# A change to a kernel

A Trainium2 kernel in Tile. Each change is traced through the code before it is run; then its result is given, and at the end why.

## The inputs

From the reference program:

~~~python
D_MODEL = 1024
BATCH = 1
SEQ = 256
DEPTH = 1
HEAD_DIM = 64
RWKV_HEADS = 12
RWKV_WIDTH = RWKV_HEADS * HEAD_DIM
DECAY_LORA = 64
ICLR_LORA = 64
GATE_LORA = 128
ATTN_GROUPS = ((128, 1), (512, 4), (2048, 16))
HEADS_PER_GROUP = 4
ATTN_HEADS = HEADS_PER_GROUP * len(ATTN_GROUPS)
ATTN_WIDTH = ATTN_HEADS * HEAD_DIM
ATTN_OUT_WIDTH = HEADS_PER_GROUP * HEAD_DIM
ATTN_BLOCK = 128
ROPE_THETA = 10000.0
D_FF = -(-8 * D_MODEL // (3 * 256)) * 256
SHIFT_WIDTH = 3 * RWKV_WIDTH + DECAY_LORA + ICLR_LORA + GATE_LORA
IN_WIDTH = SHIFT_WIDTH + 3 * ATTN_WIDTH + 2 * D_MODEL
NORM_EPS = 1e-6
GN_EPS = 64e-5
DEPTH_2 = 2
N_META = 16
BLOCK = 128
N_PAD = BLOCK - N_META
FOX_HEADS = 8
FOX_HEAD_DIM = D_MODEL // 16
FOX_WIDTH = FOX_HEADS * FOX_HEAD_DIM
GLA_HEADS = 4
GLA_WIDTH = D_MODEL // 2
GLA_DV = GLA_WIDTH // GLA_HEADS
GLA_DK = GLA_DV // 2
GLA_KWIDTH = GLA_HEADS * GLA_DK
GLA_GATE_RANK = 16
GLA_GATE_TEMP = 16.0
D_FF_2 = ((8 * D_MODEL // 3 + 127) // 128) * 128
def setup_inputs(seed=0):
    out = dict(first_inputs(seed))
    for name, value in second_inputs(seed + 1).items():
        if name != "x":
            out[name + "_2"] = value
    return out
def setup_inputs(seed=0):
    import zlib
    import numpy as np
    out = dict(_drawn_inputs(seed))
    spreads = {}
    factors = {'w2': 8.0,
     'lnx_b': 4.845,
     'g_gla_out_2': 11.777,
     'g_post_ffn1_2': 3.055,
     'g_pre_ffn2_2': 4.045,
     'g_post_ffn2_2': 5.836,
     'b_f_2': 46.968,
     'g_post_mix_2': 3.161}
    for name, (base, spread) in spreads.items():
        noise = np.random.default_rng([zlib.crc32(name.encode()), seed]).standard_normal(out[name].shape)
        drawn = base * np.exp(spread * noise) if base else spread * noise
        out[name] = __import__('jax').numpy.asarray(drawn.astype(out[name].dtype))
    for name, factor in factors.items():
        out[name] = (out[name] * factor).astype(out[name].dtype)
    return out
~~~

## The kernel

This version passes the check below. Parts that the changes do not touch are left out, as marked.

~~~python
import numpy as np
from contextlib import ExitStack
import concourse.bass as bass
import concourse.tile as tile
from concourse import mybir
from concourse.masks import make_identity
F32 = mybir.dt.float32
F32R = mybir.dt.float32r
AF = mybir.ActivationFunctionType
ALU = mybir.AluOpType
AX = mybir.AxisListType
PSUM = bass.MemoryType.PSUM
P = 128
D = 1024
KT = 8
DFF = 2816
FT = 22
EPS = 1e-6
NM = 16
class Net:
    def __init__(self, tc, I, O):
        self.tc, self.nc, self.I, self.O = tc, tc.nc, I, O
        self.n = 0
        self.set_, self.set_load, self.set_users = None, None, []
        self.bg = None
    def dbg(self, name, ap):
        pass
    def nm(self, s):
        self.n += 1
        return f"{s}_{self.n}"
    def setup(self, ctx):
        tc, nc = self.tc, self.nc
        self.cp = ctx.enter_context(tc.tile_pool(name="const", bufs=1))
        self.wp = ctx.enter_context(tc.tile_pool(name="wts", bufs=1))
        self.gp = ctx.enter_context(tc.tile_pool(name="glob", bufs=1))
        self.pp = ctx.enter_context(tc.tile_pool(name="ps", bufs=1, space=PSUM))
        self.ident = self.cp.tile([P, P], F32, name="ident")
        make_identity(nc, self.ident)
        self.ones = self.cp.tile([P, P], F32, name="ones")
        nc.vector.memset(self.ones, 1.0)
        self.h = self.cp.tile([P, KT, 272], F32, name="h")
        cv = self.cp.tile([P, 3], F32, name="cv")
        self.eps, self.pln2, self.gne = [cv[:, i:i + 1] for i in range(3)]
        for t_, v in ((self.eps, EPS), (self.pln2, float(10.0 * np.log(2.0))), (self.gne, 64e-5)):
            nc.vector.memset(t_, v)
    def ev(self, shape=(P, 272), dt=F32, tag="ev", bufs=8):
        return self.gp.tile(list(shape), dt, tag=tag, name=self.nm(tag), bufs=bufs)
    def big(self, shape, dt=F32):
        return self.sp.tile(list(shape), dt, tag="big", name=self.nm("big"), bufs=7)
    def xt(self, T):
        return self.gp.tile([P, KT, T], F32R, tag="x", name=self.nm("x"), bufs=2)
    def psmm(self, shape=(P, 512)):
        return self.pp.tile(list(shape), F32, tag="mm", name=self.nm("mm"), bufs=4)
    def psx(self, shape=(P, 512)):
        return self.pp.tile(list(shape), F32, tag="px", name=self.nm("px"), bufs=4)
    def wload(self, src, k, c):
        raw = self.wp.tile([P, k, c], F32, tag="raw", name=self.nm("raw"), bufs=3)
        self.nc.sync.dma_start(raw, src)
        return raw
    def wsplit(self, raw, k, c0, c=P):
        hi = self.wp.tile([P, k, c], F32R, tag="whi", name=self.nm("whi"), bufs=4)
        lo = self.wp.tile([P, k, c], F32R, tag="wlo", name=self.nm("wlo"), bufs=4)
        r = raw[:, :, c0:c0 + c]
        self.nc.scalar.activation(hi, r, AF.Copy)
        self.nc.vector.tensor_tensor(lo, r, hi.bitcast(F32), op=ALU.subtract)
        return hi, lo
    def wview(self, w, k0, k, c0, c):
        return w[k0 * P:(k0 + k) * P, c0:c0 + c].rearrange("(k p) n -> p k n", p=P)
    def mm3(self, ps, w, x, ks, first, last, kx0=0, t0=0, T=None):
        hi, lo = w
        n = len(ks)
        for i, k in enumerate(ks):
            xh, xl = x(kx0 + k)
            if T is not None:
                xh, xl = xh[:, t0:t0 + T], xl[:, t0:t0 + T]
            m = self.nc.tensor.matmul
            m(ps, hi[:, k, :], xh, start=first and i == 0, stop=False)
            m(ps, hi[:, k, :], xl, start=False, stop=False)
            m(ps, lo[:, k, :], xh, start=False, stop=last and i == n - 1)
    def load_x(self, x):
        nc = self.nc
        xt = self.gp.tile([P, 2, D], F32, tag="fgb", name="xtok", bufs=1)
        nc.sync.dma_start(xt, x.rearrange("(a p) d -> p a d", p=P))
        for k in range(KT):
            p_ = self.psx((P, 256))
            for a in range(2):
                nc.tensor.transpose(p_[:, a * P:(a + 1) * P], xt[:, a, k * P:(k + 1) * P], self.ident)
            nc.vector.tensor_copy(self.h[:, k, NM:], p_)
    def load_meta(self):
        nc = self.nc
        mt = self.wp.tile([16, D], F32, tag="raw", name="mt", bufs=3)
        nc.gpsimd.dma_start(mt, self.I["meta_tokens_2"])
        p_ = self.psx((P, P))
        for k in range(KT):
            nc.tensor.transpose(p_[:, k * 16:(k + 1) * 16], mt[:, k * P:(k + 1) * P], self.ident[:16, :16])
        nc.vector.tensor_copy(self.h[:, :, :NM], p_.rearrange("p (k t) -> p k t", k=KT))
    def proj(self, w, x, c0, n, T, t0, out):
        m = 0
        while m < n:
            c = min(2, n - m)
            raw = self.wload(self.wview(w, 0, KT, c0 + m * P, c * P), KT, c * P)
            for s in range(c):
                p_ = self.psmm((P, T))
                self.mm3(p_, self.wsplit(raw, KT, s * P), x, range(KT), True, True, t0=t0, T=T)
                out(m + s, p_)
            m += c
            if self.bg is not None:
                next(self.bg, None)
    def rstd(self, ss_ps, T, scale=1.0 / D, bias=None, out=None):
        nc = self.nc
        r = self.gp.tile([P, T], F32, tag="rstd", name=self.nm("rstd"), bufs=2) if out is None else out
        self.act(r, ss_ps, AF.Ln, bias=self.eps if bias is None else bias, scale=scale)
        self.act(r, r, AF.Exp, scale=-0.5)
        return r
    def act(self, out, in_, func, **kw):
        tc, nc = self.tc, self.nc
        name = {AF.Exp: "natural_log_exp_and_others", AF.Ln: "natural_log_exp_and_others",
                AF.Silu: "silu_and_others", AF.Sigmoid: "sigmoid_and_others"}.get(func)
        if name is None:
            assert func == AF.Tanh
            name = self.set_ if self.set_ in ("silu_and_others", "sigmoid_and_others") else "silu_and_others"
        dep = mybir.DependencyInfo(mybir.DependencyClass.NoSync, mybir.DependencyReason.DATA)
        if name != self.set_:
            ld = nc.scalar.preload_act_table_set(name).ins
            for i in self.set_users + ([self.set_load] if self.set_load is not None else []):
                tc.add_manual_dep(ld, i.name, dep, reason="table")
            self.set_, self.set_load, self.set_users = name, ld, []
        i = nc.scalar.activation(out, in_, func, **kw).ins
        tc.add_manual_dep(i, self.set_load.name, dep, reason="table")
        self.set_users.append(i)
    def prenorm(self, h, g, T):
        nc = self.nc
        xh, xl = self.xt(T), self.xt(T)
        acc = self.ev((P, T), tag="acc", bufs=2)
        for k in range(KT):
            self.prenorm_k(h, g, T, k, xh, xl, acc)
        return self.prenorm_end(xh, xl, acc, T)
    def to_next(self, g, h, T, f, row=None):
        nc = self.nc
        st = []
        def after(k):
            if k == 0:
                st.extend([self.xt(T + (2 if row is not None else 0)) for _ in range(2)])
                st.append(self.ev((P, T), tag="acc", bufs=2))
                if row is not None:
                    a, b = [t_[:, :, T:T + 1].rearrange("p k o -> p (k o)") for t_ in st[:2]]
                    nc.scalar.activation(a, row(), AF.Copy)
                    nc.vector.tensor_tensor(b, row(), a.bitcast(F32), op=ALU.subtract)
                    for t_ in st[:2]:
                        nc.gpsimd.memset(t_[:, :, T + 1:].bitcast(F32), 0.0)
            self.prenorm_k(h, g() if callable(g) else g, T, k, *st)
        f(after)
        return self.prenorm_end(*st, T)
    def prenorm_k(self, h, g, T, k, xh, xl, acc):
        nc = self.nc
        nc.scalar.activation(xh[:, k, :T], h[:, k, :], AF.Copy, scale=g[:, k:k + 1])
        nc.vector.scalar_tensor_tensor(xl[:, k, :T], h[:, k, :], g[:, k:k + 1], xh[:, k, :T].bitcast(F32),
                                       op0=ALU.mult, op1=ALU.subtract)
        if k == 0:
            nc.scalar.activation(acc, h[:, k, :], AF.Square)
        else:
            sq = self.ev((P, T))
            nc.scalar.activation(sq, h[:, k, :], AF.Square)
            nc.vector.tensor_add(acc, acc, sq)
    def prenorm_end(self, xh, xl, acc, T):
        ss = self.psx((P, T))
        self.nc.tensor.matmul(ss, self.ones, acc, start=True, stop=True)
        r = self.rstd(ss, T)
        return (lambda k: (xh[:, k, :], xl[:, k, :])), r
    def ffn(self, x, rstd, w_in, w_out, T, g_post, h, after, extra=0):
# ... lines 171 to 201 left out
    def proj_post(self, w, kgs, x, T, g, h, after):
        nc = self.nc
        fg = self.gp.tile([P, KT, T], F32, tag="fgb", name=self.nm("fgb"), bufs=1)
        acc = None
        ss = None
        for cp in range(4):
            raws = [self.wload(self.wview(w, k0, kn, cp * 256, 256), kn, 256) for k0, kn in kgs]
            for s in range(2):
                m = 2 * cp + s
                p_ = self.psmm((P, T))
                for raw, (k0, kn) in zip(raws, kgs):
                    self.mm3(p_, self.wsplit(raw, kn, s * P), x, range(kn), k0 == 0, k0 + kn == kgs[-1][0] + kgs[-1][1], kx0=k0)
                sq = self.ev((P, T), tag="acc", bufs=2) if m == 0 else self.ev((P, T))
                nc.scalar.activation(sq, p_, AF.Square)
                nc.scalar.activation(fg[:, m, :], p_, AF.Copy, scale=g[:, m:m + 1])
                if m == 0:
                    acc = sq
                elif m < KT - 1:
                    nc.vector.tensor_add(acc, acc, sq)
                else:
                    ss = self.psx((P, T))
                    nc.tensor.matmul(ss, self.ones, acc, start=True, stop=False)
                    nc.tensor.matmul(ss, self.ones, sq, start=False, stop=True)
        r = self.rstd(ss, T)
        for k in range(KT):
            t = self.ev((P, T))
            nc.vector.tensor_mul(t, fg[:, k, :], r)
            nc.vector.tensor_add(h[:, k, :], h[:, k, :], t)
            after(k)
    def merge(self, parts, T):
        nc = self.nc
        yh, yl = self.xt(T), self.xt(T)
        for cp in range(4):
            raws = [self.wload(self.wview(w, 0, kn, cp * 256, 256), kn, 256) for w, kn, _, _ in parts]
            for s in range(2):
                m = 2 * cp + s
                ys = []
                for raw, (_, kn, o, gate) in zip(raws, parts):
                    p_ = self.psmm((P, T))
                    self.mm3(p_, self.wsplit(raw, kn, s * P), o, range(kn), True, True)
                    y = self.ev((P, T))
                    nc.vector.scalar_tensor_tensor(y, gate[:, m, :], 1.0, p_, op0=ALU.add, op1=ALU.mult)
                    ys.append(y)
                nc.vector.tensor_add(ys[0], ys[0], ys[1])
                nc.scalar.activation(yh[:, m, :], ys[0], AF.Copy, scale=0.5)
                nc.vector.scalar_tensor_tensor(yl[:, m, :], ys[0], 0.5, yh[:, m, :].bitcast(F32),
                                               op0=ALU.mult, op1=ALU.subtract)
        return lambda k: (yh[:, k, :], yl[:, k, :])
RW = 768
NP = 6
E05 = float(np.exp(-0.5))
def consts1():
    c = {}
    f = np.arange(P)[:, None] % 64
# ... lines 256 to 278 left out
class Block1(Net):
    def start1(self, C):
        nc, cp, I = self.nc, self.cp, self.I
        T = 256
        rows = {}
        tiles = []
# ... lines 285 to 302 left out
        for pr, n in tiles:
            pt = self.psx((P, P))
            nc.tensor.transpose(pt[:, :n], pr[:n, :], self.ident[:n, :n])
            pc = cp.tile([P, n], F32, name=self.nm("pcol"))
# ... lines 307 to 309 left out
        self.sc = cp.tile([P, KT], F32, name="silu_c")
        self.act(self.sc, c1["c"], AF.Silu)
        self.mod = cp.tile([P, 48], F32, name="mod")
        h = self.h[:, :, NM:]
        self.h1 = h
        for _ in self.modulation([0, 4, 1, 5, 2, 6, 3, 7]):
# ... lines 316 to 325 left out
        xn = self.gp.tile([P, KT, T], F32, tag="fgb", name=self.nm("xn"), bufs=1)
        for k in range(KT):
            nc.vector.tensor_mul(xn[:, k, :], h[:, k, :], r)
        g1 = cp.tile([P, KT], F32, name="g1")
        nc.vector.scalar_tensor_tensor(g1, self.mod[:, 8:16], 1.0, c1["g_pre_mix"], op0=ALU.add, op1=ALU.mult)
        xh, xl = self.xt(T), self.xt(T)
        for k in range(KT):
            nc.vector.tensor_scalar(xn[:, k, :], xn[:, k, :], g1[:, k:k + 1], self.mod[:, k:k + 1], op0=ALU.mult, op1=ALU.add)
            nc.scalar.activation(xh[:, k, :], xn[:, k, :], AF.Copy)
            nc.vector.tensor_tensor(xl[:, k, :], xn[:, k, :], xh[:, k, :].bitcast(F32), op=ALU.subtract)
        self.dbg("h", xh.bitcast(F32))
        return lambda k: (xh[:, k, :], xl[:, k, :])
    def modulation(self, cols):
        nc = self.nc
        for c in cols:
            raw = self.wload(self.wview(self.I["w_ada"][0], 0, KT, c * 256, 256), KT, 256)
            ps = self.psmm((P, 256))
            for k in range(KT):
                g = 32 * (k % 4)
                nc.tensor.matmul(ps[g:g + 32, :], self.sc[:, k:k + 1].to_broadcast([P, 32]), raw[:, k, :],
                                 start=k < 4, stop=k >= 4, tile_position=(0, g))
            row = self.ev((P, 256))
            nc.vector.tensor_copy(row, ps)
            pt = self.psmm((P, 2, P))
            for j in range(2):
                nc.tensor.transpose(pt[:, j, :], row[:, j * P:(j + 1) * P], self.ident)
            m = self.mod[:, 2 * c:2 * c + 2]
            nc.vector.tensor_reduce(m, pt[:, :, 0:P:32], axis=AX.X, op=ALU.add)
            nc.vector.tensor_add(m, m, self.c1["b_ada"][:, 2 * c:2 * c + 2])
            yield
    def s3(self, shape=(P, 3, 256), dt=F32):
        return self.mp.tile(list(shape), dt, tag="s3", name=self.nm("s3"), bufs=18)
    def q4(self):
        return self.mp.tile([P, 1056], F32, tag="q4", name=self.nm("q4"), bufs=3)
    def e1(self, shape=(P, 256)):
        return self.mp.tile(list(shape), F32, tag="e1", name=self.nm("e1"), bufs=4)
    def g8(self, n=KT):
        return self.mp.tile([P, n, 256], F32, tag="g8", name=self.nm("g8"), bufs=2)
    def mixer1(self, x, C, ctx_pool, after):
        nc, I = self.nc, self.I
        T = 256
        self.mp = mp = ctx_pool.enter_context(self.tc.tile_pool(name="mix1", bufs=1))
        w = I["w_in"][0]
        one = mp.tile([P, 3 * 256 + 3 * 128 + 5 * 64 + 2 * 32], F32, name="one")
# ... lines 370 to 375 left out
        self.k1 = k
        dilr = self.s3((P, 768))
        nc.gpsimd.dma_start(dilr, C["dil"])
        self.dil = mp.tile([P, 768], F32R, name="dil")
        nc.vector.tensor_copy(self.dil, dilr)
        self.identr1 = mp.tile([P, P], F32R, name="identr1")
        nc.vector.tensor_copy(self.identr1, self.ident)
        lora = self.s3((P, RW))
        nc.gpsimd.dma_start(lora[0:64], I["w2"][0])
        nc.gpsimd.dma_start(lora[64:128], I["a2"][0])
        c1 = self.c1
        omu = mp.tile([P, 20], F32, name="omu")
        nc.vector.tensor_scalar(omu, c1["mu_shift"], -1.0, 1.0, op0=ALU.mult, op1=ALU.add)
        oka = mp.tile([P, 6], F32, name="oka")
        nc.vector.tensor_scalar(oka, c1["k_a"], -1.0, 1.0, op0=ALU.mult, op1=ALU.add)
        def shifted(m, p_, out):
            nc.scalar.activation(out, p_, AF.Copy, scale=omu[:, m:m + 1])
            nc.vector.scalar_tensor_tensor(out[:, 1:], p_[:, :T - 1], c1["mu_shift"][:, m:m + 1], out[:, 1:],
                                           op0=ALU.mult, op1=ALU.add)
        lw = mp.tile([P, 2, T], F32, name="lw")
        self.proj(w, x, 2304, 2, T, 0, lambda m, p_: shifted(18 + m, p_, lw[:, m, :]))
        self.act(lw[0:64, 0, :], lw[0:64, 0, :], AF.Tanh)
        self.act(lw[:, 1, :], lw[:, 1, :], AF.Sigmoid)
        sa = [[self.s3(), self.s3()] for _ in range(2)]
        for i, b in enumerate(("w0", "a0")):
            r = slice(64 * i, 64 * i + 64)
            for p in range(NP):
                z = self.psx((P, T))
                nc.tensor.matmul(z, lora[r, p * P:(p + 1) * P], lw[r, 0, :], start=True, stop=True)
                self.act(sa[p // 3][i][:, p % 3, :], z, AF.Sigmoid, bias=c1[b][:, p:p + 1])
        ys = []
        for hf in range(2):
            sg, aa = sa[hf]
            ops = [self.s3() for _ in range(4)]
            pv, bon = self.s3(), self.s3()
            pc = mp.tile([P, 3, 4], F32, tag="pc", name=self.nm("pc"), bufs=2)
            for p0, n in ((0, 2), (2, 1)):
                pk, pr = {}, {}
                for base, store in ((6, pk), (0, pr), (12, None)):
                    def out(m, p_):
                        t_ = pv[:, p0 + m, :] if store is None else self.e1()
                        shifted(base + 3 * hf + p0 + m, p_, t_)
                        if store is not None:
                            store[p0 + m] = t_
                    self.proj(w, x, (base + 3 * hf + p0) * P, n, T, 0, out)
                for p in range(p0, p0 + n):
                    self.rwkv_prep(p, 3 * hf + p, pk[p], pr[p], pv, sg, aa, *ops, bon, pc, oka)
            ys.append((self.rwkv_chain(*ops, pv, pc, C), bon))
        z = self.rwkv_out(ys, lw[:, 1, :])
        self.bg = self.modulation(range(8, 24))
        ga, gb = self.g8(), self.g8()
        gate = lambda dst, c0: self.proj(w, x, c0, 8, T, 0, lambda m, p_: nc.scalar.activation(dst[:, m, :], p_, AF.Copy))
        gate(ga, 4864)
        aq, ak = [[self.s3(), self.s3()] for _ in range(2)]
        for dst, c0, sc in ((aq, 2560, 0.125), (ak, 3328, 1.0)):
            def out(m, p_):
                q = self.ev((P, T))
                nc.scalar.activation(q, p_, AF.Copy, scale=sc)
                rp = self.psmm((P, T))
                nc.tensor.matmul(rp, k["rot"], q, start=True, stop=True)
                t_ = self.ev((P, T))
                nc.vector.tensor_mul(t_, rp, k["sin"])
                d = dst[m // 3][:, m % 3, :]
                nc.vector.tensor_mul(d, q, k["cos"])
                nc.vector.tensor_add(d, d, t_)
            self.proj(w, x, c0, 6, T, 0, out)
        av = [self.s3((P, RW)) for _ in range(2)]
        vf = [self.ev((P, T)) for _ in range(6)]
        self.proj(w, x, 4096, 6, T, 0, lambda m, p_: nc.scalar.activation(vf[m], p_, AF.Copy))
        for a in range(2):
            for m0, m1 in ((0, 4), (4, 6)):
                p_ = self.psmm()
                for m in range(m0, m1):
                    nc.tensor.transpose(p_[:, (m - m0) * P:(m - m0 + 1) * P], vf[m][:, a * P:(a + 1) * P], self.ident)
                nc.scalar.activation(av[a][:, m0 * P:m1 * P], p_[:, :(m1 - m0) * P], AF.Copy)
        ao = self.dilated(aq, ak, av)
        gate(gb, 5888)
        for _ in self.bg:
            pass
        self.bg = None
        self.dbg("z", self.zz[0][0].bitcast(F32))
        self.dbg("z1", self.zz[1][0].bitcast(F32))
        for m in (ga, gb):
            for kk in range(KT):
                self.act(m[:, kk, :], m[:, kk, :], AF.Tanh, scale=0.5)
        yx = self.merge([(I["w_a"][0], 6, z, ga), (I["w_b"][0], 2, ao, gb)], T)
        cp = self.cp
        gm = cp.tile([P, 3, KT], F32, name="gm")
        mod = self.mod
        nc.vector.tensor_mul(gm[:, 0, :], c1["g_post_mix"], mod[:, 16:24])
        nc.vector.scalar_tensor_tensor(gm[:, 1, :], mod[:, 32:40], 1.0, c1["g_pre_ffn"], op0=ALU.add, op1=ALU.mult)
        nc.vector.tensor_mul(gm[:, 2, :], c1["g_post_ffn"], mod[:, 40:48])
        self.gm = gm
        self.proj_post(I["w_out"][0], [(0, 8)], yx, T, gm[:, 0, :], self.h1, after)
    def rwkv_prep(self, p, pa, pk, pr, pv, sg, aa, kt_, rt_, bt_, kkt, bon, pc, oka):
        nc, c1, k1 = self.nc, self.c1, self.k1
        T = 256
        col = lambda n: c1[n][:, pa:pa + 1]
        cs, cm = self.ev((P, T)), self.ev((P, T))
        nc.vector.tensor_tensor_scan(cs, k1["rst"], sg[:, p, :], 0.0, op0=ALU.mult, op1=ALU.add)
        nc.vector.tensor_sub(cm, cs, sg[:, p, :])
        ep, em = self.ev((P, T)), self.ev((P, T))
        self.act(ep, cs, AF.Exp, scale=-E05)
        self.act(cm, cm, AF.Exp, scale=-E05)
        self.act(em, cs, AF.Exp, scale=E05)
        nc.vector.tensor_copy(pc[:, p, :], ep[:, 63::64])
        nc.vector.tensor_mul(rt_[:, p, :], pr, ep)
        sq = self.ev((P, T))
        nc.scalar.activation(sq, pk, AF.Square, scale=col("k_k"))
        ss = self.psmm((P, T))
        nc.tensor.matmul(ss, k1["bo"], sq, start=True, stop=True)
        nc.vector.tensor_scalar_max(sq, ss, 1e-24)
        self.act(sq, sq, AF.Ln, scale=float(2.0 ** 20))
        self.act(sq, sq, AF.Exp, scale=-0.5, bias=self.pln2)
        nc.vector.scalar_tensor_tensor(sq, pk, col("k_k"), sq, op0=ALU.mult, op1=ALU.mult)
        nc.vector.tensor_mul(kt_[:, p, :], sq, cm)
        nc.vector.tensor_mul(sq, sq, aa[:, p, :])
        nc.vector.tensor_mul(bt_[:, p, :], sq, em)
        k2 = self.ev((P, T))
        nc.vector.tensor_scalar(k2, aa[:, p, :], col("k_a"), oka[:, pa:pa + 1], op0=ALU.mult, op1=ALU.add)
        nc.vector.tensor_mul(k2, k2, pk)
        nc.vector.tensor_mul(kkt[:, p, :], k2, em)
        nc.vector.scalar_tensor_tensor(k2, pr, col("r_k"), k2, op0=ALU.mult, op1=ALU.mult)
        bs = self.psmm((P, T))
        nc.tensor.matmul(bs, k1["bo"], k2, start=True, stop=True)
        nc.vector.tensor_mul(bon[:, p, :], bs, pv[:, p, :])
    def rwkv_chain(self, kt_, rt_, bt_, kkt, pv, pc, C):
        nc, k1, mp = self.nc, self.k1, self.mp
        NB, NH, NP = 12, 6, 3
        rows = [slice(0, 64), slice(64, 128)]
        blk = lambda t_, h, b: t_[rows[h], b // 4, (b % 4) * 64:(b % 4) * 64 + 64]
        bc = lambda m, n: m.unsqueeze(1).to_broadcast([P, n, m.shape[1]])
        mm = nc.tensor.matmul
        an = self.s3((P, NB, 64))
        a32 = self.q4()[:, :1024].rearrange("p (a b) -> p a b", a=32)
        nc.gpsimd.memset(a32[:, NB:, :], 0.0)
        for b0 in range(0, NB, NH):
            ps = self.psx((P, NH, 64))
            for b in range(NH):
                for h in range(2):
                    mm(ps[rows[h], b, :], blk(kt_, h, b0 + b), blk(bt_, h, b0 + b), start=True, stop=True)
            nc.vector.tensor_tensor(an[:, b0:b0 + NH, :], ps, bc(k1["mA"], NH), op=ALU.mult)
        q32 = [slice(32 * q, 32 * q + 32) for q in range(4)]
        for q in range(4):
            o = 32 * (q % 2)
            nc.scalar.activation(a32[q32[q], :NB, :], an[q32[q], :, o:o + 32], AF.Copy)
        l = self.q4()
        nc.vector.transpose(l[:, :1024], a32.rearrange("p a b -> p b a"))
# ... lines 524 to 533 left out
        xa, xt = [self.q4()[:, :1024].rearrange("p (b j) -> p b j", b=32) for i in range(2)]
# ... lines 535 to 537 left out
        g32 = self.mp.tile([P, NB, 32], F32, tag="g32", name=self.nm("g32"), bufs=1)
# ... lines 539 to 543 left out
        for b0 in range(0, NB, NH):
# ... lines 545 to 552 left out
            for b in range(b0, b0 + NH):
                for i, (lh, rh) in enumerate(((g32, xa), (xa, g32))):
                    for q in range(4):
                        mm(ps[q32[q], i, b - b0, :], lh[q32[q], b, :], rh[q32[q], b, :], start=True, stop=True,
                           tile_position=(32 * q, 32 * q))
            for i in range(2):
                for q in range(4):
                    o = 32 * (q % 2)
                    nc.scalar.activation(x64[i][q32[q], b0:b0 + NH, o:o + 32], ps[q32[q], i], AF.Copy)
        g64 = self.s3((P, NB, 64))
        nc.gpsimd.tensor_copy(g64, bc(k1["eye64"], NB))
        tt = self.s3((P, NB, 64))
        for b0 in range(0, NB, NH):
            ps = self.psx((P, NH, 64))
# ... lines 567 to 569 left out
            nc.vector.copy_predicated(g64[:, b0:b0 + NH, :], bc(k1["m32"].bitcast(u32), NH), ps)
            ps = self.psx((P, NH, 64))
            for b in range(b0, b0 + NH):
                for h in range(2):
                    mm(ps[rows[h], b - b0, :], x64[0][rows[h], b, :], g64[rows[h], b, :], start=True, stop=True)
            nc.scalar.activation(tt[:, b0:b0 + NH, :], ps, AF.Copy)
        y = self.s3()
        S = None
        H2 = [(p, h) for p in range(NP) for h in range(2)]
        for c in range(4):
            B = lambda t_, p, h: blk(t_, h, 4 * p + c)
            tok = self.s3((P, 4, NP, 64))
            kv = self.s3((P, 4, NP, 64))
            akt, bbt, bkt, btok = [tok[:, i] for i in range(4)]
            ktok, vtok, R, U = [kv[:, i] for i in range(4)]
            for dst, lh, rh, m in ((akt, kkt, kt_, "mK"), (bbt, bt_, rt_, "mB"), (bkt, kkt, rt_, "mB")):
                ps = self.psx((P, NP, 64))
                for p, h in H2:
                    mm(ps[rows[h], p, :], B(lh, p, h), B(rh, p, h), start=True, stop=True)
                nc.vector.tensor_tensor(dst, ps, bc(k1[m], NP), op=ALU.mult)
            for dst, src in ((vtok, pv), (btok, bt_), (ktok, kkt)):
                ps = self.psx((P, NP, 64))
                for p, h in H2:
                    mm(ps[rows[h], p, :], B(src, p, h), self.ident[rows[h], rows[h]], start=True, stop=True)
                nc.scalar.activation(dst, ps, AF.Copy)
            ps = self.psx((P, NP, 64))
            for p, h in H2:
# ... lines 597 to 604 left out
            if c < 3:
                ps = self.psx((P, NP, 64))
                for p, h in H2:
                    mm(ps[rows[h], p, :], ktok[rows[h], p, :], vtok[rows[h], p, :], start=True, stop=False)
                    mm(ps[rows[h], p, :], btok[rows[h], p, :], U[rows[h], p, :], start=False, stop=True)
                S2 = mp.tile([P, NP, 64], F32, tag="S", name=self.nm("S"), bufs=2)
                if c:
                    nc.vector.tensor_add(S2, S, ps)
                    src = S2
                else:
                    src = ps
                nc.vector.tensor_tensor(S2, src, pc[:, :, c:c + 1].to_broadcast([P, NP, 64]), op=ALU.mult)
            ps = self.psx((P, NP, 64))
            for p, h in H2:
                mm(ps[rows[h], p, :], vtok[rows[h], p, :], bkt[rows[h], p, :], start=True, stop=False)
                if c:
                    mm(ps[rows[h], p, :], S[rows[h], p, :], B(rt_, p, h), start=False, stop=False)
                mm(ps[rows[h], p, :], U[rows[h], p, :], bbt[rows[h], p, :], start=False, stop=True)
            nc.scalar.activation(y[:, :, c * 64:(c + 1) * 64], ps, AF.Copy)
            if c < 3:
                S = S2
        return y
    def rwkv_out(self, ys, sgate):
        nc, c1, k1 = self.nc, self.c1, self.k1
        T = 256
        g2 = self.s3((P, RW))
        nc.gpsimd.dma_start(g2, self.I["g2"][0])
        zz = [(self.s3((P, 3, T), F32R), self.s3((P, 3, T), F32R)) for _ in range(2)]
        self.zz = zz
        for p in range(NP):
            y, bon = ys[p // 3]
            zh, zl = zz[p // 3]
            q = p % 3
            col = lambda n: c1[n][:, p:p + 1]
            d = self.psx((P, T))
            nc.tensor.matmul(d, k1["cen"], y[:, q, :], start=True, stop=True)
            sq = self.ev((P, T))
            nc.scalar.activation(sq, d, AF.Square)
            ss = self.psx((P, T))
            nc.tensor.matmul(ss, k1["bo"], sq, start=True, stop=True)
            r = self.ev((P, T))
            self.rstd(ss, T, scale=1.0 / 64.0, bias=self.gne, out=r)
            nc.vector.tensor_mul(r, r, d)
            nc.vector.tensor_scalar(r, r, col("lnx_w"), col("lnx_b"), op0=ALU.mult, op1=ALU.add)
            nc.vector.tensor_add(r, r, bon[:, q, :])
            g = self.psx((P, T))
            nc.tensor.matmul(g, g2[:, p * P:(p + 1) * P], sgate, start=True, stop=True)
            nc.vector.tensor_mul(r, r, g)
            nc.scalar.activation(zh[:, q, :], r, AF.Copy)
            nc.vector.tensor_tensor(zl[:, q, :], r, zh[:, q, :].bitcast(F32), op=ALU.subtract)
        return lambda k: (zz[k // 3][0][:, k % 3, :], zz[k // 3][1][:, k % 3, :])
    def dilated(self, aq, ak, av):
        nc = self.nc
        rows = [slice(0, 64), slice(64, 128)]
        ao = [self.s3((P, 2, 256), F32R) for _ in range(2)]
        self.ao = ao
        mm = nc.tensor.matmul
        o = None
        for s in range(4):
            r = rows[s % 2]
            m = lambda g: 2 * g + s // 2
            A, B, Cc = self.psx(), self.psx(), self.psx()
            for t_, c0, g, q, n, mc in ((A, 0, 0, 1, 256, 0), (A, 256, 1, 1, 256, 256), (B, 0, 2, 1, 256, 512),
                                        (Cc, 0, 0, 0, 128, 128), (Cc, 128, 1, 0, 128, 384), (Cc, 256, 2, 0, 128, 640)):
                mm(t_[:, c0:c0 + n], aq[m(g) // 3][r, m(g) % 3, q * P:(q + 1) * P], ak[m(g) // 3][r, m(g) % 3, :n], start=True, stop=False)
                mm(t_[:, c0:c0 + n], self.identr1, self.dil[:, mc:mc + n], start=False, stop=True)
            st = self.mp.tile([P, 10], F32, tag="dst", name=self.nm("dst"), bufs=2)
            nc.vector.tensor_reduce(st[:, 0:1], A, axis=AX.X, op=ALU.max, negate=True)
            nc.vector.tensor_reduce(st[:, 1:2], B[:, :256], axis=AX.X, op=ALU.max, negate=True)
            nc.vector.tensor_reduce(st[:, 2:3], Cc[:, :384], axis=AX.X, op=ALU.max, negate=True)
            nc.vector.tensor_tensor(st[:, 0:1], st[:, 0:1], st[:, 1:2], op=ALU.min)
            pr, pr0 = self.s3((P, 768)), self.s3((P, 384))
            for i, (t_, b, n, dst) in enumerate(((A, 0, 512, pr[:, :512]), (B, 0, 256, pr[:, 512:]), (Cc, 2, 384, pr0))):
                self.act(dst, t_[:, :n], AF.Exp, bias=st[:, b:b + 1], accum_out=st[:, 3 + i:4 + i])
            nc.vector.tensor_add(st[:, 6:7], st[:, 3:4], st[:, 4:5])
            nc.vector.tensor_copy(st[:, 7:8], st[:, 5:6])
            nc.vector.reciprocal(st[:, 8:10], st[:, 6:8])
            nc.vector.tensor_scalar_mul(pr, pr, st[:, 8:9])
            nc.vector.tensor_scalar_mul(pr0, pr0, st[:, 9:10])
            if s % 2 == 0:
                o = self.psx((P, 256))
            for g in range(3):
                pt = self.psx((P, 384))
                nc.tensor.transpose(pt[:, 0:128], pr0[:, g * P:(g + 1) * P], self.ident)
                nc.tensor.transpose(pt[:, 128:256], pr[:, g * 256:g * 256 + P], self.ident)
                nc.tensor.transpose(pt[:, 256:384], pr[:, g * 256 + P:(g + 1) * 256], self.ident)
                pts = self.s3((P, 384))
                if g == 1:
                    nc.vector.tensor_copy(pts, pt)
                else:
                    nc.scalar.activation(pts, pt, AF.Copy)
                c = slice((4 * g + s) * 64, (4 * g + s) * 64 + 64)
                mm(o[r, :], av[0][:, c], pts[:, 0:256], start=g == 0, stop=False, skip_group_check=True)
                mm(o[r, P:], av[1][:, c], pts[:, 256:384], start=False, stop=g == 2, skip_group_check=True)
            if s % 2:
                nc.scalar.activation(ao[0][:, s // 2, :], o, AF.Copy)
                nc.vector.tensor_tensor(ao[1][:, s // 2, :], o, ao[0][:, s // 2, :].bitcast(F32), op=ALU.subtract)
        return lambda k: (ao[0][:, k, :], ao[1][:, k, :])
# ... lines 703 to 710 left out
    mm = np.zeros((P, 16))
# ... lines 712 to 722 left out
class Block2(Net):
    def setup2(self, ctx, C):
        nc, I = self.nc, self.I
        T = 272
        self.sp = cp = ctx.enter_context(self.tc.tile_pool(name="work", bufs=1))
        msk = self.gt((P, 416))
        nc.gpsimd.dma_start(msk, C["foxmask"])
        self.foxmask = cp.tile([P, 416], F32R, name="foxmask")
        nc.vector.tensor_copy(self.foxmask, msk)
        self.ident_r = cp.tile([P, P], F32R, name="ident_r")
        nc.vector.tensor_copy(self.ident_r, self.ident)
        self.foxmeta = cp.tile([P, 16], F32, name="foxmeta")
        nc.gpsimd.dma_start(self.foxmeta, C["foxmeta"])
        self.sel = cp.tile([P, 8], F32, name="sel")
        nc.gpsimd.dma_start(self.sel, C["sel"])
        self.glamask = cp.tile([P, 5, P], F32, name="glamask")
# ... lines 739 to 751 left out
        self.pcol = cp.tile([P, n], F32, name="pcol2")
        nc.vector.tensor_copy(self.pcol, pt[:, :n])
        self.col = {k: self.pcol[:, a:a + m] for k, (a, m) in self.col.items()}
        for w in ("g_post_ffn1_2", "g_post_ffn2_2"):
            for l in range(2):
                g = cp.tile([P, KT], F32, name=f"{w}_{l}h")
                nc.vector.tensor_scalar_mul(g, self.col[w, l], 0.5)
                self.col[w, l] = g
        self.bf = cp.tile([P, 2], F32, name="bf")
# ... lines 761 to 763 left out
        self.wal = cp.tile([P, 2, 256], F32, name="wal")
        nc.gpsimd.dma_start(self.wal[32:48], I["w_alpha_up_2"].rearrange("l r n -> r l n"))
    def block2(self, x, r):
        T = 272
        h, c = self.h, self.col
        for l in range(2):
            I = self.I
# ... lines 771 to 784 left out
    def tok_major(self, vf, vt, vm):
        nc = self.nc
        for a in range(3):
            p_ = self.psx()
            n = 16 if a == 2 else P
            lo = 0 if a == 2 else 16 + a * P
            for k in range(4):
                nc.tensor.transpose(p_[:n, k * P:(k + 1) * P], vf[k][:, lo:lo + n], self.ident)
            nc.scalar.activation(vm if a == 2 else vt[:, a, :], p_[:n], AF.Copy)
    def mixer(self, x, rstd, l, q0, hq, after):
        nc, sp = self.nc, self.sp
        T = 272
        Tq = T - q0
        rq = rstd[:, q0:]
        w = self.I["w_in_2"][l]
        rawz = self.wp.tile([P, KT, P], F32, tag="raw", name=self.nm("raw"), bufs=3)
# ... lines 801 to 803 left out
        p_ = self.psmm((P, T))
        self.mm3(p_, self.wsplit(rawz, KT, 0), x, range(KT), True, True)
        fg = sp.tile([P, T], F32, tag="fg", name=self.nm("fg"), bufs=1)
        nc.vector.tensor_mul(fg, p_, rstd)
        ncum = sp.tile([P, T], F32, tag="ncum", name=self.nm("ncum"), bufs=1)
# ... lines 809 to 826 left out
        for nmv, c0 in (("gv", 2056), ("fv", 1024)):
# ... lines 828 to 830 left out
            m_ = sp.tile([16, 512], F32, tag=nmv + "m", name=self.nm(nmv), bufs=1)
# ... lines 832 to 841 left out
        gr = sp.tile([P, 4, Tq], F32, tag="gr", name=self.nm("gr"), bufs=1)
        self.proj(w, x, 2584, 4, Tq, q0, lambda m, p_: nc.vector.tensor_mul(gr[:, m, :], p_, rq))
        ma, mb = self.big([P, KT, Tq]), self.big([P, KT, Tq])
        of = self.fox(fq, fk, vt["fv"], ncum, q0)
        self.proj(w, x, 3096, 8, Tq, q0, lambda m, p_: nc.vector.tensor_mul(ma[:, m, :], p_, rq))
        self.proj(w, x, 4120, 8, Tq, q0, lambda m, p_: nc.vector.tensor_mul(mb[:, m, :], p_, rq))
        self.dbg(f"fox{l}", of.bitcast(F32))
        self.dbg(f"att{l}", att[0][0]); self.dbg(f"atb{l}", att[0][1]); self.dbg(f"at0{l}", att[1][0])
        rg, oraw = self.gla_out(att, vt["gv"], q0)
        self.act(gr, gr, AF.Silu)
        og = self.big([P, 8, Tq], F32R)
        for h in range(4):
            nc.vector.tensor_mul(oraw[h], oraw[h], rg[h])
            nc.vector.scalar_tensor_tensor(oraw[h], oraw[h], self.col["g_gla_out_2", l][:, h:h + 1], gr[:, h, :],
                                           op0=ALU.mult, op1=ALU.mult)
            nc.scalar.activation(og[:, h, :], oraw[h], AF.Copy)
            nc.vector.tensor_tensor(og[:, 4 + h, :], oraw[h], og[:, h, :].bitcast(F32), op=ALU.subtract)
        self.dbg(f"gla{l}", og.bitcast(F32))
        for m in (ma, mb):
            for k in range(KT):
                self.act(m[:, k, :], m[:, k, :], AF.Tanh, scale=0.5)
        y = self.merge([(w_, 4, (lambda k, o=o: (o[:, k, :], o[:, 4 + k, :])), g_) for w_, o, g_ in
                        ((self.I["w_fox_o_2"][l], of, ma), (self.I["w_gla_o_2"][l], og, mb))], Tq)
        self.proj_post(self.I["w_out_2"][l], [(0, 8)], y, Tq,
                       self.col["g_post_mix_2", l], hq, after)
    def logsig(self, z, bias, n, T, shape):
        nc = self.nc
        zb = self.gt(shape)
        a = self.gt(shape)
        for p in range(n):
            src, d = (z[p], zb[:, p]) if n > 1 else (z, zb)
            nc.scalar.activation(d, src, AF.Identity, bias=bias[p])
        nc.scalar.activation(a, zb, AF.Abs)
        self.act(a, a, AF.Exp, scale=-1.0)
        self.act(a, a, AF.Ln, bias=1.0)
        nc.vector.scalar_tensor_tensor(zb, zb, 0.0, a, op0=ALU.min, op1=ALU.subtract)
        return zb
    def gt(self, shape, dt=F32):
        return self.sp.tile(list(shape), dt, tag="gt", name=self.nm("gt"), bufs=4)
    def gla_att(self, gq, gk, cb, q0):
        nc, sp = self.nc, self.sp
        T = 272
        S = 1.0 / 16.0
        a4 = self.big([P, 8 * T])
        att = [a4[:, e * 768:(e + 1) * 768].rearrange("p (a b c) -> p a b c", a=2, b=3) for e in range(2)]
        at0 = [a4[:16, 1536:1536 + 2 * T].rearrange("p (a t) -> p a t", a=2),
               sp.tile([16, 2, T], F32, tag="at01", name=self.nm("at01"), bufs=1)]
# ... lines 889 to 908 left out
        def mm(out, e, kh, qh, p, s0, sn, t0, tn):
            nc.tensor.matmul(out, kh[rows[e], p, s0:s0 + sn], qh[rows[e], p, t0:t0 + tn], start=True, stop=True)
# ... lines 911 to 913 left out
        def blocks(ps, qh, kh, i):
            for e in range(2):
                for p in range(2):
                    for a in range(2):
                        b = NM + a * P
                        mm(ps[e][:, p, a, :], e, kh, qh, p, b, P, b, P)
                    if meta:
                        mm(meta[e][:, p, i, :], e, kh, qh, p, 0, 16, 0, 16)
        def merge(ps, i):
            for e in range(2):
                dst = att[e][:, :, 0:3:2, :]
                msk = self.glamask[:, i, :].unsqueeze(1).unsqueeze(1)
                if i == 0:
                    nc.vector.tensor_tensor(dst, ps[e], msk.to_broadcast([P, 2, 2, P]), op=ALU.mult)
                else:
                    nc.vector.copy_predicated(dst, msk.bitcast(mybir.dt.uint32).to_broadcast([P, 2, 2, P]), ps[e])
        qh, kh = level(128, False)
        ps = [self.psx((P, 2, P)) for e in range(2)]
# ... lines 932 to 947 left out
        ps = [self.psx((P, 2, 2, P)) for e in range(2)]
# ... lines 949 to 975 left out
    def gla_out(self, att, v, q0):
        nc = self.nc
        T = 272
        Tq = T - q0
        at, at0 = att
# ... lines 981 to 999 left out
    def fox(self, fq, fk, v, ncum, q0):
        nc, sp = self.nc, self.sp
        T = 272
        vt, vm = v
        of = self.big([P, 8, T - q0], F32R)
        pm = sp.tile([16, 8, 16], F32, tag="pm", name=self.nm("pm"), bufs=1)
        rows = [slice(0, 64), slice(64, 128)]
        sel = lambda h, n: self.sel[rows[h % 2], h:h + 1].to_broadcast([64, n])
        if not q0:
            ps = [self.psx((16, 4, 16)) for e in range(2)]
            sm = sp.tile([16, 4, 2, 16], F32, tag="sm", name=self.nm("sm"), bufs=1)
# ... lines 1011 to 1017 left out
            mx = sp.tile([16, 8], F32, tag="smx", name=self.nm("smx"), bufs=2)
# ... lines 1019 to 1021 left out
            mx = sp.tile([16, 8], F32, tag="smx", name=self.nm("smx"), bufs=2)
# ... lines 1023 to 1029 left out
        for p in range(4):
            o = self.psx((P, T))
            for e in range(2):
# ... lines 1033 to 1040 left out
                st = sp.tile([P, 6], F32, tag="st", name=self.nm("st"), bufs=3)
# ... lines 1042 to 1068 left out
class Kernel(Block1, Block2):
    def run(self, ctx, C, out):
        nc, I = self.nc, self.I
        T = 256
# ... lines 1073 to 1090 left out
_INS = """x c w_ada b_ada g_pre_mix g_post_mix w_in mu_shift w0 w2 a0 a2 g2 k_k k_a r_k lnx_w lnx_b w_a w_b w_out
# ... lines 1092 to 1094 left out
def kernel(**inputs):
# ... lines 1096 to 1098 left out
    arrays, I, C = {}, {}, {}
# ... lines 1100 to 1103 left out
    for name, a in arrays.items():
        ap = nc.dram_tensor(name, a.shape, mybir.dt.from_np(a.dtype), kind="ExternalInput").ap()
# ... lines 1106 to 1109 left out
    out = nc.dram_tensor("out_0", (256, D), F32, kind="ExternalOutput").ap()
# ... lines 1111 to 1116 left out
~~~

## The check

Each version is built for the chip and then run in the instruction-level simulator with its race detector on. The run must end, and the outputs must be finite and agree with the reference within bounds. A version can fail by a data race, a semaphore race, a deadlock, NaN or inf, wrong values, a read of memory that it has not written, or a refusal by the build. The simulator fills memory that was never written with NaN and refuses most reads of bytes that still belong to an earlier tile. Tile gives a tile its slot at its first write; tiles of one tag take their slots in the order in which the code first writes them, while other ready work may be reordered; a deadlock over slots is found when the kernel is built. The race detector takes semaphore waits and drains, with what follows from them, as order. Queue order serves between TensorE's matmuls and transposes, except in the row-tile case below; on another engine it does not order a compute instruction's write after an earlier compute instruction's read, whatever the distance. It also counts as data races, when nothing orders them, two engines on one PSUM bank and 32-partition quadrant, reads included; two matmuls from different row tiles of one tiling mode into one bank and quadrant; and two Pool instructions in which different Q7 cores both read or both write the same 16 partitions, the cores being counted from each operand's start partition. A wait on an engine's compute instruction covers its earlier compute instructions. Most reads of SBUF or PSUM bytes last written under another tensor's name are refused, padding included.

## Change 1, to the kernel above

~~~diff
--- before.py
+++ after.py
@@ -228,19 +228,20 @@
             nc.vector.tensor_mul(t, fg[:, k, :], r)
             nc.vector.tensor_add(h[:, k, :], h[:, k, :], t)
             after(k)
-    def merge(self, parts, T):
+    def merge(self, parts, T, gates):
         nc = self.nc
         yh, yl = self.xt(T), self.xt(T)
         for cp in range(4):
-            raws = [self.wload(self.wview(w, 0, kn, cp * 256, 256), kn, 256) for w, kn, _, _ in parts]
+            gt = gates(cp)
+            raws = [self.wload(self.wview(w, 0, kn, cp * 256, 256), kn, 256) for w, kn, _ in parts]
             for s in range(2):
                 m = 2 * cp + s
                 ys = []
-                for raw, (_, kn, o, gate) in zip(raws, parts):
+                for raw, (_, kn, o), gate in zip(raws, parts, gt):
                     p_ = self.psmm((P, T))
                     self.mm3(p_, self.wsplit(raw, kn, s * P), o, range(kn), True, True)
                     y = self.ev((P, T))
-                    nc.vector.scalar_tensor_tensor(y, gate[:, m, :], 1.0, p_, op0=ALU.add, op1=ALU.mult)
+                    nc.vector.scalar_tensor_tensor(y, gate[s], 1.0, p_, op0=ALU.add, op1=ALU.mult)
                     ys.append(y)
                 nc.vector.tensor_add(ys[0], ys[0], ys[1])
                 nc.scalar.activation(yh[:, m, :], ys[0], AF.Copy, scale=0.5)
@@ -354,13 +355,11 @@
             nc.vector.tensor_add(m, m, self.c1["b_ada"][:, 2 * c:2 * c + 2])
             yield
     def s3(self, shape=(P, 3, 256), dt=F32):
-        return self.mp.tile(list(shape), dt, tag="s3", name=self.nm("s3"), bufs=18)
+        return self.mp.tile(list(shape), dt, tag="s3", name=self.nm("s3"), bufs=23)
     def q4(self):
         return self.mp.tile([P, 1056], F32, tag="q4", name=self.nm("q4"), bufs=3)
     def e1(self, shape=(P, 256)):
         return self.mp.tile(list(shape), F32, tag="e1", name=self.nm("e1"), bufs=4)
-    def g8(self, n=KT):
-        return self.mp.tile([P, n, 256], F32, tag="g8", name=self.nm("g8"), bufs=2)
     def mixer1(self, x, C, ctx_pool, after):
         nc, I = self.nc, self.I
         T = 256
@@ -404,7 +403,10 @@
                 nc.tensor.matmul(z, lora[r, p * P:(p + 1) * P], lw[r, 0, :], start=True, stop=True)
                 self.act(sa[p // 3][i][:, p % 3, :], z, AF.Sigmoid, bias=c1[b][:, p:p + 1])
         ys = []
+        yy = self.gp.tile([P, 2 * RW], F32, tag="fgb", name="yy", bufs=1)
         for hf in range(2):
+            if hf:
+                self.bg = self.modulation(range(8, 24))
             sg, aa = sa[hf]
             ops = [self.s3() for _ in range(4)]
             pv, bon = self.s3(), self.s3()
@@ -420,12 +422,9 @@
                     self.proj(w, x, (base + 3 * hf + p0) * P, n, T, 0, out)
                 for p in range(p0, p0 + n):
                     self.rwkv_prep(p, 3 * hf + p, pk[p], pr[p], pv, sg, aa, *ops, bon, pc, oka)
-            ys.append((self.rwkv_chain(*ops, pv, pc, C), bon))
-        z = self.rwkv_out(ys, lw[:, 1, :])
-        self.bg = self.modulation(range(8, 24))
-        ga, gb = self.g8(), self.g8()
-        gate = lambda dst, c0: self.proj(w, x, c0, 8, T, 0, lambda m, p_: nc.scalar.activation(dst[:, m, :], p_, AF.Copy))
-        gate(ga, 4864)
+            y = yy[:, hf * RW:(hf + 1) * RW].rearrange("p (a t) -> p a t", a=3)
+            self.rwkv_chain(*ops, pv, pc, C, y)
+            ys.append((y, bon))
         aq, ak = [[self.s3(), self.s3()] for _ in range(2)]
         for dst, c0, sc in ((aq, 2560, 0.125), (ak, 3328, 1.0)):
             def out(m, p_):
@@ -448,17 +447,23 @@
                 for m in range(m0, m1):
                     nc.tensor.transpose(p_[:, (m - m0) * P:(m - m0 + 1) * P], vf[m][:, a * P:(a + 1) * P], self.ident)
                 nc.scalar.activation(av[a][:, m0 * P:m1 * P], p_[:, :(m1 - m0) * P], AF.Copy)
-        ao = self.dilated(aq, ak, av)
-        gate(gb, 5888)
         for _ in self.bg:
             pass
         self.bg = None
+        z = self.rwkv_out(ys, lw[:, 1, :])
+        ao = self.dilated(aq, ak, av)
         self.dbg("z", self.zz[0][0].bitcast(F32))
         self.dbg("z1", self.zz[1][0].bitcast(F32))
-        for m in (ga, gb):
-            for kk in range(KT):
-                self.act(m[:, kk, :], m[:, kk, :], AF.Tanh, scale=0.5)
-        yx = self.merge([(I["w_a"][0], 6, z, ga), (I["w_b"][0], 2, ao, gb)], T)
+        def gates(cp):
+            r = [[], []]
+            for i, c0 in enumerate((4864, 5888)):
+                def out(m, p_):
+                    g = self.ev((P, T))
+                    self.act(g, p_, AF.Tanh, scale=0.5)
+                    r[i].append(g)
+                self.proj(w, x, c0 + cp * 256, 2, T, 0, out)
+            return r
+        yx = self.merge([(I["w_a"][0], 6, z), (I["w_b"][0], 2, ao)], T, gates)
         cp = self.cp
         gm = cp.tile([P, 3, KT], F32, name="gm")
         mod = self.mod
@@ -499,7 +504,7 @@
         bs = self.psmm((P, T))
         nc.tensor.matmul(bs, k1["bo"], k2, start=True, stop=True)
         nc.vector.tensor_mul(bon[:, p, :], bs, pv[:, p, :])
-    def rwkv_chain(self, kt_, rt_, bt_, kkt, pv, pc, C):
+    def rwkv_chain(self, kt_, rt_, bt_, kkt, pv, pc, C, y):
         nc, k1, mp = self.nc, self.k1, self.mp
         NB, NH, NP = 12, 6, 3
         rows = [slice(0, 64), slice(64, 128)]
@@ -573,7 +578,6 @@
                 for h in range(2):
                     mm(ps[rows[h], b - b0, :], x64[0][rows[h], b, :], g64[rows[h], b, :], start=True, stop=True)
             nc.scalar.activation(tt[:, b0:b0 + NH, :], ps, AF.Copy)
-        y = self.s3()
         S = None
         H2 = [(p, h) for p in range(NP) for h in range(2)]
         for c in range(4):
@@ -623,7 +627,6 @@
             nc.scalar.activation(y[:, :, c * 64:(c + 1) * 64], ps, AF.Copy)
             if c < 3:
                 S = S2
-        return y
     def rwkv_out(self, ys, sgate):
         nc, c1, k1 = self.nc, self.c1, self.k1
         T = 256
@@ -860,8 +863,9 @@
         for m in (ma, mb):
             for k in range(KT):
                 self.act(m[:, k, :], m[:, k, :], AF.Tanh, scale=0.5)
-        y = self.merge([(w_, 4, (lambda k, o=o: (o[:, k, :], o[:, 4 + k, :])), g_) for w_, o, g_ in
-                        ((self.I["w_fox_o_2"][l], of, ma), (self.I["w_gla_o_2"][l], og, mb))], Tq)
+        y = self.merge([(w_, 4, (lambda k, o=o: (o[:, k, :], o[:, 4 + k, :]))) for w_, o in
+                        ((self.I["w_fox_o_2"][l], of), (self.I["w_gla_o_2"][l], og))], Tq,
+                       lambda cp: [[g[:, 2 * cp + s, :] for s in range(2)] for g in (ma, mb)])
         self.proj_post(self.I["w_out_2"][l], [(0, 8)], y, Tq,
                        self.col["g_post_mix_2", l], hq, after)
     def logsig(self, z, bias, n, T, shape):
~~~

### Trace

1. The hunks, in order.
 - `merge` gains `gates`. `gt = gates(cp)` runs at the head of each `cp` trip, parts become 3-tuples, and the gate operand is `gate[s]`. `yh, yl` (tag "x") and the tags raw, whi, wlo, mm and ev are touched.
 - `s3` goes from 18 to 23 bufs; `g8` is removed.
 - `yy` is a `[P, 1536]` F32 tile of tag "fgb" (bufs 1). `self.bg` now starts at `hf == 1`.
 - `rwkv_chain` takes `y` as a view of `yy`. `rwkv_out` and both gate projections move.
 - `rwkv_out` now stands before `dilated`, after the background loop. A `gates` closure runs `proj` on `x` inside `merge`, writing ev tiles.
 - `rwkv_chain` loses `y = self.s3()` and its return.
 - Block 2 passes slices of `ma` and `mb` as gates.

2. Space. Removing `g8` frees 2 × 8 × 256 × 4 = 16384 bytes per partition. Five more s3 slots of 3 × 256 × 4 = 3072 bytes take 15360. The sum falls by 1024 bytes. `yy` is 6144 bytes and shares a slot that already holds 8 × 256 × 4 = 8192. Space is not the problem.

3. Does `yy` collide with its neighbours on "fgb"? The order of first writes is `xtok`, `xn`, `yy`, then `fg` of `proj_post`. `xn` is last read in `start1`, by the lines that fill `xh` and `xl`. `yy` is first written by `nc.scalar.activation(y[:, :, c * 64:(c + 1) * 64], ps, AF.Copy)` and last read by `nc.tensor.matmul(d, k1["cen"], y[:, q, :], ...)`, which comes before `proj_post`. Each half writes chunks c = 0..3 of three blocks, which covers all 768 columns; half 1 starts at column 768. No unwritten column is read.

4. Does the background generator run out or overlap wrongly? `modulation(range(8, 24))` has 16 trips. In half 1, `proj` calls `next` once per pair: 3 for the (0, 2) group and 3 for (2, 1). Then aq gives 3, ak 3 and av 3, which is 15. The loop `for _ in self.bg: pass` runs the 16th. `mod` columns 16..47 are therefore complete before `gm` reads them. `self.bg = None` precedes the gate projections, so they draw nothing from it.

5. Are six `vf` tiles plus a `row` more than ev's 8 slots? First writes go vf0, vf1, row, vf2, vf3, row, vf4, vf5, row. Each `row` is freed by its two transposes, so six `vf` and at most two rows fit. This closes on `bufs=8`.

6. Gate arithmetic. Formerly the projection was copied and then put through `AF.Tanh, scale=0.5`; now `self.act(g, p_, AF.Tanh, scale=0.5)` reads PSUM directly, which the Trainium skill allows ScalarE. The value is the same. The table goes from the exp/ln set to `silu_and_others` once, with dependencies only on earlier users and the earlier load. `r[i].append(g)` runs while `i` has its own value, because `proj` is called at once. The VectorE combine still has one PSUM tensor input.

7. What does `merge` now read that it did not read before? `self.proj(w, x, c0 + cp * 256, 2, T, 0, out)` reads `x`, that is `xh` and `xl` returned by `start1` as `lambda k: (xh[:, k, :], xl[:, k, :])`. Both come from `xt`: tag "x", `bufs=2`. The call of `mixer1` in `run` is left out; the printed `start1` return is the F32R pair that `mm3` needs. So both slots of "x" are held by the mixer input until its last reader, which is now `gates(3)`. In the earlier code the last reader was `gate(gb, 5888)`, before `merge`.

8. `merge` also asks for `yh, yl = self.xt(T), self.xt(T)` on the same tag. The first write of `yh` is `nc.scalar.activation(yh[:, m, :], ys[0], AF.Copy, scale=0.5)` at cp = 0, s = 0. It needs a slot, so it needs `xh` or `xl` released, and a release depends on all accessors of the tile, among them the matmuls of `gates(1)`, `gates(2)` and `gates(3)`.

9. Could the scheduler go ahead with `gates(1..3)` first and write `yh` afterwards? That would need every other resource to suffice without any `yh` write. Tag ev, 8 slots, with first writes in code order:
 - cp 0: four gates g, then y00 and y01. After `tensor_add(ys[0], ys[0], ys[1])` y01 is free; y00 (`ys[0]`) is held, because its readers are the blocked `yh` and `yl` writes. The s = 0 gates are free. s = 1 leaves a second `ys[0]` held and the other gates free. Held: 2.
 - cp 1: four gates make 6. s = 0 adds two y (8), then frees one y and two gates (5). s = 1 adds two (7), then frees one y and two gates (4). Held: four `ys[0]`.
 - cp 2: four gates make 8. The next first write is y of s = 0, a ninth tile.
 Nothing is free there. The four gates wait for that y, since `scalar_tensor_tensor(y, gate[s], ...)` is their only reader. The four `ys[0]` wait for `yh` and `yl`.

10. Does anything break the ring? `yh` waits for the release of `xh` or `xl`; both wait for the matmuls of `gates(3)`, which write tiles of tag mm, and the four slots of mm are held by cp 2's products until cp 2's y tiles are written. Those y tiles wait for a slot held by a `ys[0]` that only the write of `yh` frees. `yl` stands likewise behind the other of the two. No printed line frees either x slot sooner, as `mm3` reads all eight k of both halves for every output tile. The ring closes on every order that the tag rule allows.

11. Correction to a possible reading of step 9: `y` could not borrow from another tag, since `y = self.ev((P, T))` and `g = self.ev((P, T))` both take the default tag "ev" with 8 bufs.

12. Remaining places. Tag raw has 3 slots: the gate raws are consumed before the two part raws are loaded, so it does not jam alone. Tag s3 after the two halves holds two `bon`, four aq/ak, two av, `g2` and four zz, 13 of 23; `dilated` adds two `ao` and a few temporaries after `bon` and `g2` are freed. Block 2's gates are slices of already finished `ma` and `mb`, and no x projection stands inside that merge, so `yh` and `yl` there get the slots.

13. Weighing. One fault is found, certain on every schedule: the mixer input keeps both slots of tag "x" through `merge`, while `merge` must write `yh` and `yl` into that tag, and ev's eight slots cannot carry the pending sums to the last gate projection. The forecast is a deadlock over slots, found when the kernel is built and so before any numeric check.

Verdict before the run: it deadlocks (chance of passing: 4 in 100).

### Result

The version deadlocked.

~~~text
DeadlockException: Deadlock detected!
Tile x_667_4023 (needed by I-4197, InstActivation from kernel.py::247) is waiting for a slot of tag 'x' of pool 'glob' (bufs=2); all of that tag's slots are held by x_61_330, x_62_331.
Tile ev_764_4609 (needed by I-4610, InstTensorScalarPtr from kernel.py::244) is waiting for a slot of tag 'ev' of pool 'glob' (bufs=8); all of that tag's slots are held by ev_692_4181, ev_700_4222, ev_728_4395, ev_736_4436, ev_745_4485, ev_749_4516, ev_754_4549, ev_758_4580.
Tile mm_778_4670 (needed by I-4675, InstMatmult from kernel.py::77) is waiting for a slot of tag 'mm' of pool 'ps' (bufs=4); all of that tag's slots are held by mm_761_4586, mm_765_4611, mm_769_4627, mm_773_4652.
Tile whi_798_4801 (needed by I-4803, InstActivation from kernel.py::64) is waiting for a slot of tag 'whi' of pool 'wts' (bufs=4); all of that tag's slots are held by whi_779_4671, whi_783_4702, whi_788_4735, whi_792_4766.
Tile raw_823_4954 (needed by I-4955, InstDMACopy from kernel.py::58) is waiting for a slot of tag 'raw' of pool 'wts' (bufs=3); all of that tag's slots are held by raw_795_4796, raw_796_4798, raw_814_4887.
If the tiles on a line above must be live at the same time, raise bufs= for their tag or give some of them another tag.
  line 1115, in kernel: with tile.TileContext(nc) as tc:
~~~

## Trying a fix

Steps 8 to 10 found this fault. x_667_4023 is `yh`, waiting at line 247 for a slot of 'x' held by the mixer input x_61_330 and x_62_331. ev_764_4609, written at line 244, is the cp 2 product facing eight full 'ev' slots. The mm, whi and raw lines queue behind it.

~~~diff
--- before.py
+++ after.py
@@ -229,7 +229,9 @@
             nc.vector.tensor_add(h[:, k, :], h[:, k, :], t)
             after(k)
-    def merge(self, parts, T, gates):
-        nc = self.nc
-        yh, yl = self.xt(T), self.xt(T)
+    def merge(self, parts, T, gates, dst=None):
+        nc = self.nc
+        if dst is None:
+            xh, xl = self.xt(T), self.xt(T)
+            dst = lambda k: (xh[:, k, :], xl[:, k, :])
         for cp in range(4):
             gt = gates(cp)
@@ -245,8 +247,9 @@
                     ys.append(y)
                 nc.vector.tensor_add(ys[0], ys[0], ys[1])
-                nc.scalar.activation(yh[:, m, :], ys[0], AF.Copy, scale=0.5)
-                nc.vector.scalar_tensor_tensor(yl[:, m, :], ys[0], 0.5, yh[:, m, :].bitcast(F32),
+                yh, yl = dst(m)
+                nc.scalar.activation(yh, ys[0], AF.Copy, scale=0.5)
+                nc.vector.scalar_tensor_tensor(yl, ys[0], 0.5, yh.bitcast(F32),
                                                op0=ALU.mult, op1=ALU.subtract)
-        return lambda k: (yh[:, k, :], yl[:, k, :])
+        return dst
 RW = 768
 NP = 6
@@ -464,5 +467,7 @@
                 self.proj(w, x, c0 + cp * 256, 2, T, 0, out)
             return r
-        yx = self.merge([(I["w_a"][0], 6, z), (I["w_b"][0], 2, ao)], T, gates)
+        yt = [(self.s3((P, 3, T), F32R), self.s3((P, 3, T), F32R)) for _ in range(3)]
+        yx = self.merge([(I["w_a"][0], 6, z), (I["w_b"][0], 2, ao)], T, gates,
+                        lambda k: (yt[k // 3][0][:, k % 3, :], yt[k // 3][1][:, k % 3, :]))
         cp = self.cp
         gm = cp.tile([P, 3, KT], F32, name="gm")
~~~

In block 1 the merged halves now take six tiles of tag s3, so no write waits for `xh` or `xl`. With four zz and two ao that makes 12 of 23 slots, and no byte is added. Each `ys[0]` then frees its ev slot at once, and `proj_post` reads the tiles while the pool is open. Block 2 keeps tag x. What remains is a race or a value fault from the moved stages, hidden so far by the failed build; that seems unlikely. Chance of passing: 88 in 100.

The patched version passed the check.

The pass confirms that moving block 1's merged halves to `s3` ends the ring, and that no race or wrong value was hidden behind it; the patched version was not run on a chip. The patch cures the fault, keeps the whole change and adds no order. The forecast's "no write waits for `xh` or `xl`" holds for `merge` only: later tiles of tag x still wait for them, harmlessly, since their last reader `gates(3)` no longer depends on such a write.

## Why change 1 failed

Rule, from the code and the message: a slot is released only after its tile's last reader, so a tile must not wait for a slot whose holder is still to be read by work that itself waits for that tile.

Before the change, `gate(gb, 5888)` ended the reads of the mixer input ahead of `merge`, with the results kept in `g8`. That order let `yh` and `yl` take both slots of tag x.

On a chip. The build stops while the instructions are being ordered, so no program exists and nothing reaches a chip.

The trace in hindsight. Steps 7 to 10 decided it. The 16384 and 15360 bytes, the 15 background calls plus one and the 13 `s3` tiles all recount.

Step 12 says "the gate raws are consumed before the two part raws are loaded". With `bufs=3` the first part raw can load while both gate raws are unread, and nothing orders it later. The conclusion that raw does not jam alone is unaffected.

The failed build settles that no other ready work breaks the ring. Step 7 inferred the call of `mixer1` in the left-out part of `run`, and the holder names fit it. The failing version never ran, so it tested no values; the patched version did run, and its outputs, which depend on the gates, are within bounds.

To carry over. When a projection moves inside a loop that also writes new tiles of the tag holding that projection's input, find the input's new last reader and count the intermediate tiles that must wait until it is reached.
